# A change to a kernel

A Trainium2 kernel in Tile. Each change is traced through the code before it is run; then its result is given, and at the end why.

## The inputs

From the reference program:

~~~python
D_MODEL = 1024
BATCH = 1
SEQ = 1024
DEPTH = 1
SSM_GROUP = 16
SSM_WIDTH = D_MODEL // 2
SSM_GROUPS = SSM_WIDTH // SSM_GROUP
SSM_STATE = 64
CONV_WIDTH = D_MODEL
CONV_K = 3
D_FF = 4 * D_MODEL
NORM_EPS = 1e-6
DT_MIN = 1e-3
DT_MAX = 1e-1
SPLIT_SIZES = (SSM_WIDTH, CONV_WIDTH, CONV_WIDTH, CONV_WIDTH, D_MODEL, D_MODEL)
IN_COLS = sum(SPLIT_SIZES)
SPLIT_POINTS = tuple(int(v) for v in np.cumsum(SPLIT_SIZES)[:-1])
kernel_name = "hybrid_s5_shortconv_gated_block"
~~~

The reference program's inputs, by name, type and shape:

~~~text
x: float32 [1, 1024, 1024]
norm_mix_g: float32 [1, 1024]
w_in: float32 [1, 1024, 5632]
b_in: float32 [1, 5632]
lam_re: float32 [1, 32, 64]
lam_im: float32 [1, 32, 64]
log_dt: float32 [1, 32]
ssm_b_re: float32 [1, 32, 64, 16]
ssm_b_im: float32 [1, 32, 64, 16]
ssm_c_re: float32 [1, 32, 16, 64]
ssm_c_im: float32 [1, 32, 16, 64]
ssm_d: float32 [1, 512]
w_glu_a: float32 [1, 512, 1024]
w_glu_b: float32 [1, 512, 1024]
conv_w: float32 [1, 3, 1024]
conv_b: float32 [1, 1024]
w_conv_out: float32 [1, 1024, 1024]
w_out: float32 [1, 1024, 1024]
norm_mlp_g: float32 [1, 1024]
w_ff1: float32 [1, 1024, 4096]
w_ff2: float32 [1, 4096, 1024]
norm_final_g: float32 [1024]
~~~

## The kernel

This version passes the check below. Parts that the changes do not touch are left out, as marked.

~~~python
import math
from contextlib import ExitStack
import concourse.bass as bass
import concourse.tile as tile
from concourse import mybir
from concourse._compat import with_exitstack
from concourse.masks import make_identity
F32 = mybir.dt.float32
F32R = mybir.dt.float32r
I32 = mybir.dt.int32
AF = mybir.ActivationFunctionType
ALU = mybir.AluOpType
P = 128
D = 1024
S = 1024
HALF = 512
EPS = 1e-6
MAGIC = 12582912.0
NQ = 16
CH = 4
NC = S // CH
DFF = 4096
N_PLAIN = 4
N_GROUP = (32 - N_PLAIN) // 2
LAST = 256
PREPARE = 20.0
N_WARM = 9
BESIDE = {"u": 0.4, "val": 0.62, "cg": 0.25, "bg": 0.38, "co": 0.28, "gs": 0.5, "gc": 0.5, "glu": 0.3}
C_LRE, C_LIM, C_LDT, C_DSK, C_BIN, C_G1, C_G2, C_GF, C_CW, C_CB = 0, 16, 32, 48, 64, 108, 116, 124, 132, 156
N_PAR = 164
@with_exitstack
def block_kernel(ctx, tc, x_t, par, ssm, w_u, win, wco, wglu, wo, w1, w2, out):
    nc = tc.nc
    V, A, G, T = nc.vector, nc.scalar, nc.gpsimd, nc.tensor
    cpool = ctx.enter_context(tc.tile_pool(name="cpool", bufs=1))
    wpool = ctx.enter_context(tc.tile_pool(name="wpool", bufs=6))
    tpool = ctx.enter_context(tc.tile_pool(name="tpool", bufs=6))
    apool = ctx.enter_context(tc.tile_pool(name="apool", bufs=34))
    psum_ctx = ctx.enter_context(ExitStack())
    psum = psum_ctx.enter_context(tc.tile_pool(name="psum", bufs=8, space=bass.MemoryType.PSUM))
    def unit(name, dt=F32):
        return apool.tile([P, S], dt, tag="u", name=name)
    def half(name, dt=F32):
        return tpool.tile([P, HALF], dt, tag="t", name=name)
    def bank(name):
        return psum.tile([P, HALF], F32, tag="b", name=name)
    HS = [slice(0, HALF), slice(HALF, S)]
    pt = cpool.tile([P, N_PAR], F32, name="pt")
    ident = cpool.tile([P, P], F32, name="ident")
    ones32 = cpool.tile([P, P], F32, name="ones32")
    mhalf = cpool.tile([P, P], F32R, name="mhalf")
    def col(c):
        return pt[:, c:c + 1]
    stream = []
    raws, parts = {}, {}
    def w_load(n):
        if n < len(stream) and n not in raws:
            r = wpool.tile([P, 8, P], F32, tag="w", name=f"wr{n}")
            nc.sync.dma_start(r, stream[n])
            raws[n] = r
    def w_split(n):
        if n < len(stream):
            r = raws.pop(n)
            hi = wpool.tile([P, 8, P], F32R, tag="w", name=f"wh{n}")
            lo = wpool.tile([P, 8, P], F32R, tag="w", name=f"wl{n}")
            A.activation(hi, r, AF.Copy)
            V.tensor_sub(lo, r, hi.bitcast(F32))
            parts[n] = (hi, lo)
    beside = []
    clock = {"pe": 0.0, "credit": 0.0, "job": None}
    def start(gen):
        beside.append([gen, 0.0])
    def draw():
        moved = True
        while moved and clock["credit"] > 0:
            moved = False
            for item in list(beside):
                if item[1] > clock["pe"] or clock["credit"] <= 0:
                    continue
                moved = True
                took = next(item[0], None)
                if took is None:
                    beside.remove(item)
                elif took < 0:
                    item[1] = clock["pe"] - took
                else:
                    clock["credit"] -= took
        clock["credit"] = min(clock["credit"], 1.0)
    def drain():
        while beside:
            clock["pe"] += 1.0
            clock["credit"] = 1.0
            draw()
    def products(ps, w, idx, xs, cols, start=True, stop=True):
        wh, wl = w
        n = len(idx)
        for i, (j, (xh, xl)) in enumerate(zip(idx, xs)):
            T.matmul(ps, wh[:, j, :], xh[:, cols], start=start and i == 0, stop=False)
            T.matmul(ps, wh[:, j, :], xl[:, cols], start=False, stop=False)
            T.matmul(ps, wl[:, j, :], xh[:, cols], start=False, stop=stop and i == n - 1)
            t = 3 * 0.216 * (cols.stop - cols.start) / HALF
            clock["pe"] += t
            clock["credit"] += BESIDE.get(clock["job"], 0.0) * t
            if i % 4 == 3 or i == n - 1:
                draw()
# ... lines 106 to 154 left out
    spool = cvs.enter_context(tc.tile_pool(name="spool", bufs=1))
    swork = cvs.enter_context(tc.tile_pool(name="swork", bufs=12))
    xg = []
    sq = unit("sq")
    def add_square(k):
        if k == 0:
            A.activation(sq, xr[k], AF.Square)
        else:
            A.activation(xr[k], xr[k], AF.Square)
            V.tensor_add(sq, sq, xr[k])
    for k in range(8):
        xh, xl = unit(f"xh{k}", F32R), unit(f"xl{k}", F32R)
# ... lines 167 to 179 left out
    U = [None] * 4
    ut = [None] * 4
    def evac_u(b, ps):
        ut[b] = unit(f"ut{b}")
        for h in range(2):
            V.tensor_mul(ut[b][:, HS[h]], ps[h], rstd[:, HS[h]])
# ... lines 186 to 201 left out
    def sp(name, w=NQ):
        if name not in names:
            if name in ("th", "tl", "mags"):
                names[name] = spool.tile([P, w], F32, name=f"sp_{name}")
            else:
                o = scratch["used"]
                scratch["used"] = o + w
                names[name] = scratch["t"][:, o:o + w]
        return names[name]
    bc_raw = spool.tile([P, 4, NQ, 16], F32, name="bc_raw")
    bbr = spool.tile([P, NQ, 16], F32, name="bbr")
    bbi = spool.tile([P, NQ, 16], F32, name="bbi")
    asc_r = spool.tile([P, NQ, 5], F32, name="asc_r")
    asc_i = spool.tile([P, NQ, 5], F32, name="asc_i")
    dsc_r = spool.tile([P, NQ, 4], F32, name="dsc_r")
    dsc_i = spool.tile([P, NQ, 4], F32, name="dsc_i")
    iota = spool.tile([P, NC], F32, name="iota")
    Bk = spool.tile([P, 2, 2, P], F32, name="Bk")
    Vk2 = [spool.tile([P, 2, 2, 160], F32, name=f"Vk{i}") for i in range(2)]
    Mk2 = [spool.tile([P, 2, P], F32, name=f"Mk{i}") for i in range(2)]
    WT = spool.tile([P, 2, 2, P], F32, name="WT")
    def rint(dst, src):
        V.tensor_scalar(dst, src, MAGIC, MAGIC, op0=ALU.add, op1=ALU.subtract)
    class E:
        tensor_scalar = G.tensor_scalar
        tensor_copy = G.tensor_copy
        def scalar_tensor_tensor(out, a, scalar, b, op0, op1):
            t = sp("product", 2 * NQ)[:, :out.shape[1]]
            G.tensor_scalar(t, a, scalar, None, op0=op0)
            G.tensor_tensor(out, t, b, op=op1)
        def tensor_mul(out, a, b):
            G.tensor_tensor(out, a, b, op=ALU.mult)
        def tensor_add(out, a, b):
            G.tensor_tensor(out, a, b, op=ALU.add)
        def tensor_sub(out, a, b):
            G.tensor_tensor(out, a, b, op=ALU.subtract)
        def rint(out, a):
            G.tensor_scalar(out, a, MAGIC, MAGIC, op0=ALU.add, op1=ALU.subtract)
    def exp_into(dst, src, w, nm):
        x, k, r, p, k1 = (sp(f"e{nm}{i}", w) for i in range(5))
        i1, i2 = (sp(f"e{nm}{i}", w).bitcast(I32) for i in (5, 6))
# ... lines 243 to 260 left out
        ii = unit("iota_i").bitcast(I32)[:, :NC]
        G.iota(ii, pattern=[[1, NC]], base=0, channel_multiplier=0)
# ... lines 263 to 266 left out
        den, t3 = sp("den"), sp("t3")
# ... lines 268 to 280 left out
        t1, t2 = sp("t1"), sp("t2")
# ... lines 282 to 314 left out
        E.tensor_scalar(t1, k, 0.25, None, op0=ALU.mult)
        E.rint(t1, t1)
        E.scalar_tensor_tensor(m, t1, -4.0, k, op0=ALU.mult, op1=ALU.add)
        E.tensor_scalar(t1, m, 0.0, 2.0, op0=ALU.max, op1=ALU.mult)
# ... lines 319 to 374 left out
        E.tensor_scalar(t2, rh, c2l, None, op0=ALU.mult)
        E.scalar_tensor_tensor(t2, rl, 2.0 / math.pi, t2, op0=ALU.mult, op1=ALU.add)
        E.tensor_scalar(t1, rh, c2h, None, op0=ALU.mult)
# ... lines 378 to 383 left out
    def sh(name):
        return swork.tile([P, HALF], F32, tag="sh", name=name)
    def u_of(qq):
        return U[qq // 4][:, qq % 4, :]
# ... lines 388 to 423 left out
        V.tensor_scalar(f, a1, 0.25, None, op0=ALU.add)
# ... lines 425 to 429 left out
        A.activation(sn, a1, AF.Sin, scale=two_pi)
        A.activation(cs, f, AF.Sin, scale=two_pi)
# ... lines 432 to 469 left out
        yr, t2 = sh(f"yr{s}"), sh(f"t2{s}")
# ... lines 471 to 479 left out
        py = bank(f"psy{s}")
# ... lines 481 to 506 left out
    ssm_params()
    def inv_rms(ps, sums, nm):
        w = sums[0].shape[-1]
        n = w // P
# ... lines 511 to 522 left out
        V.scalar_tensor_tensor(y, z, 3.0, y, op0=ALU.subtract, op1=ALU.mult)
# ... lines 524 to 533 left out
        hi = t[:, 32:32 + n].bitcast(F32R)
# ... lines 535 to 537 left out
        for i, src in enumerate((hi.bitcast(F32), z)):
# ... lines 539 to 545 left out
        yield
        for i, d in enumerate(ds):
            T.matmul(ps, mhalf, d, start=i == 0, stop=i == 1)
        yield
    ps0 = [[bank(f"ps0_{e}_{h}") for h in range(2)] for e in range(3)]
    psr = [bank(f"psr{h}") for h in range(2)]
    rstd = unit("rstd")
    for i in range(N_WARM):
        T.matmul(psr[i % 2], mhalf, warm, start=True, stop=True)
    for k in range(8):
        xh, xl = xg[k]
        (wr, wh, wl), o = w0[k]
        if k == 6:
            steps = [inv_rms(psr[h], [sq[:, HS[h]]], f"r{h}") for h in range(2)]
            for g in steps:
                next(g)
        if k == 7:
            for h in range(2):
                next(steps[h])
                A.activation(rstd[:, HS[h]], psr[h], AF.Copy)
        for h in range(2):
            for e in range(3):
                wc = slice(o + e * P, o + (e + 1) * P)
                c = HS[h]
                T.matmul(ps0[e][h], wh[:, wc], xh[:, c], start=k == 0, stop=False)
                T.matmul(ps0[e][h], wh[:, wc], xl[:, c], start=False, stop=False)
                T.matmul(ps0[e][h], wl[:, wc], xh[:, c], start=False, stop=k == 7)
    w_split(0)
    w_load(2)
# ... lines 575 to 577 left out
    def ssm_z():
        for b in range(4):
            zt = late.tile([P, S], F32, tag="l", name=f"zt{b}")
            zv = zt.rearrange("p (c j) -> p j c", j=CH)
            for q in range(4):
                for j in range(CH):
                    o, i = zv[32 * q:32 * q + 32, j, :], U[b][32 * j:32 * j + 32, q, :]
                    if (q + j) % 2:
                        A.activation(o, i, AF.Copy, scale=0.5)
                    else:
                        V.tensor_scalar(o, i, 0.5, None, op0=ALU.mult)
                yield 0.4
            zh = late.tile([P, S], F32R, tag="l", name=f"zh{b}")
            zl = late.tile([P, S], F32R, tag="l", name=f"zl{b}")
            yield -2.0
            A.activation(zh, zt, AF.Copy)
            yield -2.0
            V.tensor_sub(zl, zt, zh.bitcast(F32))
# ... lines 596 to 598 left out
    Y = [None] * 8
    gs = [None] * 8
    merged = [None] * 8
    cur = {}
    late = None
    h = [None] * 8
    wo_w = []
    dram = ctx.enter_context(tc.tile_pool(name="dram", bufs=1, space=bass.MemoryType.DRAM))
    hd = [dram.tile([P, S], F32, tag=f"hd{i}", name=f"hd{i}") for i in range(8)]
    h2d = [dram.tile([P, S], F32, tag=f"h2d{i}", name=f"h2d{i}") for i in range(DFF // P)]
    def load_x(i):
        h[i] = late.tile([P, S], F32, tag="l", name=f"h{i}")
        nc.sync.dma_start(h[i], x_t[i * P:(i + 1) * P, :])
    def wtile(nm):
        return wpool.tile([P, 8, P], F32R, tag="w", name=nm)
    def raw_load(src, nm):
        r = wpool.tile([P, 8, P], F32, tag="w", name=f"r{nm}")
        nc.sync.dma_start(r, src)
        return r
    def cut(r, nm, mk):
        hi, lo = mk(f"h{nm}"), mk(f"l{nm}")
        A.activation(hi, r, AF.Copy)
        V.tensor_sub(lo, r, hi.bitcast(F32))
        return hi, lo
    wo_raw = {}
    def wo_load(i):
        if i < 8:
            r = unit(f"rwo{i}").rearrange("p (k m) -> p k m", k=8)
            nc.sync.dma_start(r, wo[i])
            wo_raw[i] = r
    def wo_cut(i):
        if i < 8:
            mk = lambda nm: unit(nm, F32R).rearrange("p (k m) -> p k m", k=8)
            wo_w.append(cut(wo_raw.pop(i), f"wo{i}", mk))
    def in_proj(n):
        ps = [bank(f"ps{n}_{i}") for i in range(2)]
        for i in range(2):
            products(ps[i], parts[n], range(8), xg, HS[i])
        return ps
    for n in range(n_main):
        job = order[n]
        k, i = job[0], job[1]
        clock["job"] = k
# ... lines 642 to 644 left out
        w = parts.get(n)
        if k == "glu" and i >= 2:
            wo_load(i - 2)
            if i > 2:
# ... lines 649 to 652 left out
        if k == "gs" and i == 1:
            drain()
            cvs.close()
            late = ctx.enter_context(tc.tile_pool(name="late", bufs=12))
            start(ssm_z())
        if k == "glu" and i == 0:
            drain()
        if k in base:
            ps = in_proj(n)
        elif k == "co":
            ps = []
            for ii in range(4):
                for hh in range(2):
                    p = bank(f"pc{n}_{ii}_{hh}")
                    products(p, w, [2 * ii, 2 * ii + 1], vg[2 * i:2 * i + 2], HS[hh])
                    o = 4 * job[2] + ii
                    if i == 0:
                        if hh == 0:
                            Y[o] = unit(f"Y{o}")
                        A.activation(Y[o][:, HS[hh]], p, AF.Copy)
                    else:
                        V.tensor_add(Y[o][:, HS[hh]], p, Y[o][:, HS[hh]])
        elif k == "glu":
            ps = []
            for hh in range(2):
                for ab in (1, 0):
                    p = bank(f"pg{n}_{ab}_{hh}")
                    products(p, w, range(4 * ab, 4 * ab + 4), zz, HS[hh])
                    ps.append(p)
        if k == "u":
            evac_u(i, ps)
            start(cut_u())
            start(ssm_step(0))
        elif k == "val":
            cur["v"] = []
            for hh in range(2):
                t, t2 = half(f"v1_{n}_{hh}"), half(f"v2_{n}_{hh}")
                V.tensor_mul(t, ps[hh], rstd[:, HS[hh]])
                A.activation(t2, t, AF.Identity, bias=col(C_BIN + base[k] + i))
                cur["v"].append(t2)
        elif k == "cg":
            vp = spool.tile([P, S + 2], F32, tag="vp", name=f"vp{i}")
# ... lines 695 to 727 left out
        elif k in ("gs", "gc"):
# ... lines 729 to 756 left out
    r2 = unit("r2")
    def wo_half(hh, after):
        c = HS[hh]
        for i in range(8):
            if hh == 0:
                wo_load(i + 6)
                wo_cut(i + 5)
            p = bank(f"pw{hh}_{i}")
            products(p, wo_w[i], range(8), merged, c)
            V.tensor_add(h[i][:, c], p, h[i][:, c])
            nc.gpsimd.dma_start(hd[i][:, c], h[i][:, c])
            if i == 0:
                A.activation(ssum[:, c], h[i][:, c], AF.Square)
            else:
                t = half(f"sq{hh}_{i}")
                A.activation(t, h[i][:, c], AF.Square)
                V.tensor_add(ssum[:, c], ssum[:, c], t)
            after(i)
    def rms_steps(hh):
        c = HS[hh]
        p = bank(f"pr2{hh}")
        g = inv_rms(p, [ssum[:, c]], f"n{hh}")
        next(g)
        yield
        next(g)
        A.activation(r2[:, c], p, AF.Copy)
        yield
    xop = {}
    def put(name, kb, src):
        if (name, kb // 2) not in xop:
            xop[name, kb // 2] = [unit(f"x{q}{name}{kb // 2}", F32R) for q in "hl"]
        o = slice((kb % 2) * HALF, (kb % 2 + 1) * HALF)
        hi, lo = (t[:, o] for t in xop[name, kb // 2])
        A.activation(hi, src, AF.Copy)
        low.append((lo, src, hi))
        lows(2)
    low = []
    def lows(keep=0):
        while len(low) > keep:
            lo, src, hi = low.pop(0)
            V.tensor_sub(lo, src, hi.bitcast(F32))
    def operand(name, kb):
        o = slice((kb % 2) * HALF, (kb % 2 + 1) * HALF)
        return [t[:, o] for t in xop[name, kb // 2]]
    def normed(k, hh):
        c = HS[hh]
        V.scalar_tensor_tensor(h[k][:, c], h[k][:, c], col(C_G2 + k), r2[:, c], op0=ALU.mult, op1=ALU.mult)
        put(f"B{1 + k // 4}{1 + hh}", k % 4, h[k][:, c])
    rms = {}
    def during_second(i):
        if i == 0:
            rms[0] = rms_steps(0)
            next(rms[0])
        elif i == 1:
            next(rms[0])
        elif i < 6:
            for k in ((0, 1), (4, 5), (2, 3), (6, 7))[i - 2]:
                normed(k, 0)
            if i == 5:
                lows()
        if i >= 4:
            plain_cut(i - 4)
    plain_w = []
    def plain_cut(i):
        if i < N_PLAIN and len(plain_w) == i:
            mk = wtile if i < 2 else lambda nm: unit(nm, F32R).rearrange("p (k m) -> p k m", k=8)
            plain_w.append(cut(raw_load(w1[i], f"p{i}"), f"p{i}", mk))
    def square_out(b, hh, r):
        f = half(f"f{b}_{hh}")
        V.tensor_mul(f, r, r)
        nc.gpsimd.dma_start(h2d[b][:, HS[hh]], f)
    def plain(b, hh, beside=None, mid=None):
        p = bank(f"pp{b}_{hh}")
        wh, wl = plain_w[b]
        for i, k in enumerate((0, 1, 4, 5, 2, 3, 6, 7)):
            xh, xl = operand(f"B{1 + k // 4}{1 + hh}", k % 4)
            T.matmul(p, wh[:, k, :], xh, start=i == 0, stop=False)
            T.matmul(p, wh[:, k, :], xl, start=False, stop=False)
            T.matmul(p, wl[:, k, :], xh, start=False, stop=i == 7)
            if i == 3 and mid:
                mid()
        if beside:
            beside()
        r = half(f"r{b}_{hh}")
        A.activation(r, p, AF.Relu)
        square_out(b, hh, r)
    wo_half(0, lambda i: None)
    wo_half(1, during_second)
    def ltile(nm, dt):
        return late.tile([P, S], dt, tag="l", name=nm).rearrange("p (a k m) -> p a k m", a=2, k=4)
    def utile(nm, dt):
        return unit(nm, dt).rearrange("p (a k m) -> p a k m", a=2, k=4)
    gw = {}
    def group_load(g):
        if g < N_GROUP:
            rs = []
            for j in range(2):
                r = wpool.tile([P, 8, P], F32, tag="w", name=f"g{g}_{j}")
                nc.sync.dma_start(r, w1[N_PLAIN + 2 * g + j])
                rs.append(r.rearrange("p (a k) m -> p a k m", a=2))
            gw[g] = {"raw": rs}
    def group_steps(g):
        if g >= N_GROUP:
            return
        (r0, r1), w = gw[g]["raw"], gw[g]
        def hi_of(nm, mk, src, n=2):
            hi = mk(f"gh{nm}{g}", F32R)
            A.activation(hi[:, :n], src, AF.Copy)
            return hi
        def lo_of(nm, mk, src, hi, n=2):
            lo = mk(f"gl{nm}{g}", F32R)
            V.tensor_sub(lo[:, :n], src, hi[:, :n].bitcast(F32))
            return lo
        t1 = utile(f"gs1_{g}", F32)
        V.tensor_add(t1[:, 0], r1[:, 0], r1[:, 1])
        V.tensor_add(t1[:, 1], t1[:, 0], r0[:, 0])
        h0 = hi_of("0", ltile, r0)
        yield
        h1 = hi_of("1", utile, t1)
        l0 = lo_of("0", ltile, r0, h0)
        w["P1"], w["P2"] = ((h0[:, i], l0[:, i]) for i in range(2))
        yield
        t2 = ltile(f"gs2_{g}", F32)
        V.tensor_add(t2[:, 0], t1[:, 1], r0[:, 1])
        V.tensor_add(t2[:, 1], r0[:, 0], r1[:, 0])
        l1 = lo_of("1", utile, t1, h1)
        w["P5"], w["P6"] = ((h1[:, i], l1[:, i]) for i in range(2))
        yield
        h2_ = hi_of("2", ltile, t2)
        yield
        l2 = lo_of("2", ltile, t2, h2_)
        w["P3"], w["P7"] = ((h2_[:, i], l2[:, i]) for i in range(2))
        h3 = hi_of("3", ltile, r1[:, 1:], 1)
        yield
        l3 = lo_of("3", ltile, r1[:, 1:], h3, 1)
        w["P4"] = (h3[:, 0], l3[:, 0])
    X_OF = {"P1": "B11", "P2": "B21", "P3": "B22", "P4": "t4", "P5": "t1", "P6": "n2", "P7": "t3"}
    def chain(p, g, name, first):
        wh, wl = gw[g][name]
        for kb in range(4):
            xh, xl = operand(X_OF[name], kb)
            T.matmul(p, wh[:, kb, :], xh, start=first and kb == 0, stop=False, skip_group_check=True)
            T.matmul(p, wh[:, kb, :], xl, start=False, stop=False, skip_group_check=True)
            T.matmul(p, wl[:, kb, :], xh, start=False, stop=kb == 3, skip_group_check=True)
    def sum_steps():
        for kb in range(4):
            t = half(f"t1_{kb}")
            V.tensor_sub(t, h[kb][:, HS[0]], h[kb][:, HS[1]])
            put("t1", kb, t)
            yield
        for kb in range(4):
            b11, b12 = (h[kb][:, HS[i]] for i in range(2))
            V.tensor_sub(b12, b12, h[kb + 4][:, HS[1]])
            V.tensor_sub(b11, b11, b12)
            put("n2", kb, b11)
            yield
        for kb in range(4):
            put("t3", kb, h[kb][:, HS[1]])
            b21 = h[kb + 4][:, HS[0]]
            V.tensor_sub(b21, b21, h[kb][:, HS[0]])
            put("t4", kb, b21)
            yield
        lows()
        yield
    sums = sum_steps()
    def some(n, *ks):
        def f():
            for k in ks:
                normed(k, 1)
            if ks and n:
                lows()
            for _ in range(n):
                next(sums, None)
        return f
    def rms_first():
        rms[1] = rms_steps(1)
        next(rms[1])
    def group_first():
        for _ in range(3):
            next(prep)
    group_load(0)
    prep = group_steps(0)
    plain(0, 0, group_first, rms_first)
    plain(1, 0, some(0, 0, 1, 4, 5), lambda: next(rms[1]))
    plain(2, 0, some(0, 2, 3, 6, 7))
    lows()
    plain(3, 0, some(3))
    plain(2, 1, some(3))
    plain(3, 1, some(2))
    group_load(1)
    plain(0, 1, some(2))
    seeds = [bank(f"seed{i}") for i in range(2)]
    for s in seeds:
        T.matmul(s, mhalf, operand("B11", 0)[0], start=True, stop=True)
    plain(1, 1, some(1))
    for _ in sums:
        pass
    prep0 = prep
    def finish_c21(g):
        r = half(f"r21_{g}")
        A.activation(r, seeds[g % 2], AF.Relu)
        square_out(N_PLAIN + 2 * g + 1, 0, r)
    def relu_square_out(b, hh, t):
        V.scalar_tensor_tensor(t, t, 0.0, t, op0=ALU.max, op1=ALU.mult)
        nc.gpsimd.dma_start(h2d[b][:, HS[hh]], t)
    n_slab = DFF // (4 * P)
    slab = {}
    raw2 = {}
    w2p = {}
    def slab_load(s):
        for c in range(4):
            t = unit(f"hr{s}_{c}")
            nc.sync.dma_start(t, h2d[4 * s + c])
            raw2[s, c] = t
    def slab_cut(s, c):
        t = raw2.pop((s, c))
        hi, lo = unit(f"fh{s}_{c}", F32R), unit(f"fl{s}_{c}", F32R)
        A.activation(hi, t, AF.Copy)
        V.tensor_sub(lo, t, hi.bitcast(F32))
        slab.setdefault(s, []).append((hi, lo))
    def w2_cut(n, mk):
        w2p[n] = cut(raw_load(w2[n], f"w2_{n}"), f"w2_{n}", mk)
    for g in range(N_GROUP):
        last_g = g == N_GROUP - 1
        b0 = N_PLAIN + 2 * g
        group_load(g + 2)
        if g == 0:
            for _ in prep0:
                pass
        prep = group_steps(g + 1)
        seed = seeds[g % 2]
        pa, pe = bank(f"pa{g}"), bank(f"pe{g}")
        chain(pa, g, "P1", True)
        A.activation(seed, pa, AF.Copy, scale=-1.0)
        next(prep, None)
        if g:
            chain(seeds[(g - 1) % 2], g - 1, "P4", False)
            finish_c21(g - 1)
        chain(pe, g, "P5", True)
        sv = late.tile([P, S], F32, tag="l", name=f"sv{g}")
        s5, v2 = (sv[:, c] for c in HS)
        A.activation(s5, pe, AF.Copy)
        next(prep, None)
        if last_g:
            slab_load(0)
        chain(pa, g, "P2", False)
        r = half(f"r11_{g}")
        A.activation(r, pa, AF.Relu)
        square_out(b0, 0, r)
        next(prep, None)
        if last_g:
            slab_cut(0, 0)
            slab_cut(0, 1)
        chain(seed, g, "P6", False)
        A.activation(v2, seed, AF.Copy)
        next(prep, None)
        if last_g:
            slab_cut(0, 2)
        chain(pe, g, "P3", False)
        t = half(f"c12_{g}")
        V.tensor_sub(t, pe, v2)
        relu_square_out(b0, 1, t)
        next(prep, None)
        if last_g:
            slab_cut(0, 3)
            w2_cut(0, wtile)
        chain(seed, g, "P7", False)
        t = half(f"c22_{g}")
        V.tensor_sub(t, seed, s5)
        relu_square_out(b0 + 1, 1, t)
        for _ in prep:
            pass
    chain(seeds[(N_GROUP - 1) % 2], N_GROUP - 1, "P4", False)
    finish_c21(N_GROUP - 1)
    h = []
    for e in range(8):
        t = late.tile([P, S], F32, tag="l", name=f"ha{e}")
        nc.sync.dma_start(t, hd[e])
        h.append(t)
    for s in range(n_slab - 1):
        slab_load(s + 1)
        for g in range(4):
            n = 4 * s + g
            if n + 1 < 4 * (n_slab - 1):
                w2_cut(n + 1, wtile)
            if s == n_slab - 2:
                mk = lambda nm: unit(nm, F32R).rearrange("p (k m) -> p k m", k=8)
                w2_cut(4 * (n_slab - 1) + g, mk)
            slab_cut(s + 1, g)
            for ii in range(2):
                e = 2 * g + ii
                for hh in range(2):
                    p = bank(f"pf{n}_{ii}_{hh}")
                    products(p, w2p[n], range(4 * ii, 4 * ii + 4), slab[s], HS[hh])
                    V.tensor_add(h[e][:, HS[hh]], p, h[e][:, HS[hh]])
    fw = [w2p[4 * (n_slab - 1) + g] for g in range(4)]
    xs = slab[n_slab - 1]
    def finish(c0, sums, hf):
        p = bank(f"pz{c0}")[:, :LAST]
        g = inv_rms(p, sums, f"z{c0}")
        yield
        next(g)
        yield
        yield
        next(g)
        for i in range(4):
            t = hf[i // 2][:, 2 * (i % 2):2 * (i % 2) + 2, :]
            V.tensor_mul(t, t, p.unsqueeze(1).to_broadcast([P, 2, LAST]))
            o = out[i * 2 * P:(i + 1) * 2 * P, c0:c0 + LAST]
            nc.sync.dma_start(o.rearrange("(e p) t -> p e t", p=P), t)
            if i % 2:
                yield
    pend = None
    for c0 in range(0, S, LAST):
        c = slice(c0, c0 + LAST)
        sums = unit(f"sums{c0}")[:, :LAST]
        hf = [unit(f"hf{c0}_{i}").rearrange("p (e t) -> p e t", e=4) for i in range(2)]
        squares = []
        for e in range(8):
            p = bank(f"pl{c0}_{e}")[:, :LAST]
            products(p, fw[e // 2], range(4 * (e % 2), 4 * (e % 2) + 4), xs, c)
            t = hf[e // 4][:, e % 4, :]
            V.tensor_add(t, p, h[e][:, c])
            sq_e = half(f"zs{c0}_{e}")[:, :LAST] if e else sums
            A.activation(sq_e, t, AF.Square)
            squares.append(sq_e)
            if e < 6:
                A.activation(t, t, AF.Copy, scale=col(C_GF + e))
            if e > 1:
                V.tensor_add(sums, sums, squares[e - 1])
            if pend:
                next(pend, None)
        for e in (6, 7):
            t = hf[1][:, e - 4, :]
            A.activation(t, t, AF.Copy, scale=col(C_GF + e))
        pend = finish(c0, [sums, squares[7]], hf)
    for _ in pend:
        pass
def _layout(x, norm_mix_g, w_in, b_in, lam_re, lam_im, log_dt, ssm_b_re, ssm_b_im, ssm_c_re, ssm_c_im,
            ssm_d, w_glu_a, w_glu_b, conv_w, conv_b, w_conv_out, w_out, norm_mlp_g, w_ff1, w_ff2,
# ... lines 1097 to 1100 left out
    def state(a):
        return a.reshape(NQ, 2, 64).transpose(1, 2, 0).reshape(P, NQ)
    def chan(a):
        return a.reshape(-1, P).T
    dt = np.broadcast_to(log_dt[0].reshape(NQ, 2).T[:, None, :], (2, 64, NQ)).reshape(P, NQ)
    dsk = np.broadcast_to(ssm_d[0].reshape(NQ, 32).T[None], (CH, 32, NQ)).reshape(P, NQ)
    par = np.concatenate(
        [state(lam_re[0]), state(lam_im[0]), dt, dsk, chan(b_in[0]), chan(norm_mix_g[0]), chan(norm_mlp_g[0]),
         chan(norm_final_g)] + [chan(conv_w[0, t]) for t in range(3)] + [chan(conv_b[0])], axis=1)
    b4 = [a[0].reshape(NQ, 2, 64, 16).transpose(1, 2, 0, 3).reshape(P, 256) for a in (ssm_b_re, ssm_b_im)]
    c4 = [a[0].reshape(NQ, 2, 16, 64).transpose(1, 3, 0, 2).reshape(P, 256) for a in (ssm_c_re, ssm_c_im)]
    def blocks(w):
        return c(w.reshape(w.shape[0] // P, P, w.shape[1] // P, P).transpose(2, 1, 0, 3))
    win = blocks(w_in[0])
    co = w_conv_out[0].reshape(4, 2, P, 2, 4, P).transpose(0, 3, 2, 4, 1, 5).reshape(8, P, 8, P)
    gl = np.stack([w_glu_a[0], w_glu_b[0]]).reshape(2, 4, P, 8, P).transpose(3, 2, 0, 1, 4).reshape(8, P, 8, P)
# ... lines 1117 to 1122 left out
def kernel(**inputs):
# ... lines 1124 to 1128 left out
    aps = {
        k: nc.dram_tensor(f"in_{k}", a.shape, mybir.dt.from_np(a.dtype), kind="ExternalInput").ap()
        for k, a in arrays.items()
    }
    out = nc.dram_tensor("out_t", (D, S), F32, kind="ExternalOutput").ap()
# ... lines 1134 to 1138 left out
~~~

## The check

Each version is built for the chip and then run in the instruction-level simulator with its race detector on. The run must end, and the outputs must be finite and agree with the reference within bounds. A version can fail by a data race, a semaphore race, a deadlock, NaN or inf, wrong values, a read of memory that it has not written, or a refusal by the build. The simulator fills memory that was never written with NaN and refuses most reads of bytes that still belong to an earlier tile. Tile gives a tile its slot at its first write; tiles of one tag take their slots in the order in which the code first writes them, while other ready work may be reordered; a deadlock over slots is found when the kernel is built. The race detector takes semaphore waits and drains, with what follows from them, as order. Queue order serves between TensorE's matmuls and transposes, except in the row-tile case below; on another engine it does not order a compute instruction's write after an earlier compute instruction's read, whatever the distance. It also counts as data races, when nothing orders them, two engines on one PSUM bank and 32-partition quadrant, reads included; two matmuls from different row tiles of one tiling mode into one bank and quadrant; and two Pool instructions in which different Q7 cores both read or both write the same 16 partitions, the cores being counted from each operand's start partition. A wait on an engine's compute instruction covers its earlier compute instructions. Most reads of SBUF or PSUM bytes last written under another tensor's name are refused, padding included.

## Change 1, to the kernel above

~~~diff
--- before.py
+++ after.py
@@ -22,12 +22,15 @@
 DFF = 4096
 N_PLAIN = 4
 N_GROUP = (32 - N_PLAIN) // 2
+FIRST_PLAIN = 32 - N_PLAIN
+N_CHUNK = 3
 LAST = 256
 PREPARE = 20.0
 N_WARM = 9
 BESIDE = {"u": 0.4, "val": 0.62, "cg": 0.25, "bg": 0.38, "co": 0.28, "gs": 0.5, "gc": 0.5, "glu": 0.3}
 C_LRE, C_LIM, C_LDT, C_DSK, C_BIN, C_G1, C_G2, C_GF, C_CW, C_CB = 0, 16, 32, 48, 64, 108, 116, 124, 132, 156
 N_PAR = 164
+X_OF = {"P1": "B11", "P5": "t1", "P2": "B21", "P6": "n2", "P3": "B22", "P7": "t3", "P4": "t4"}
 @with_exitstack
 def block_kernel(ctx, tc, x_t, par, ssm, w_u, win, wco, wglu, wo, w1, w2, out):
     nc = tc.nc
@@ -605,12 +608,18 @@
     wo_w = []
     dram = ctx.enter_context(tc.tile_pool(name="dram", bufs=1, space=bass.MemoryType.DRAM))
     hd = [dram.tile([P, S], F32, tag=f"hd{i}", name=f"hd{i}") for i in range(8)]
-    h2d = [dram.tile([P, S], F32, tag=f"h2d{i}", name=f"h2d{i}") for i in range(DFF // P)]
+    h2d = {i: dram.tile([P, S], F32, tag=f"h2d{i}", name=f"h2d{i}") for i in range(8 * N_CHUNK, DFF // P)}
+    xd = {
+        (q, nm): dram.tile([P, 4, HALF], F32, tag=f"xd{q}{nm}", name=f"xd{q}{nm}")
+        for q in range(N_CHUNK) for nm in X_OF.values()
+    }
     def load_x(i):
         h[i] = late.tile([P, S], F32, tag="l", name=f"h{i}")
         nc.sync.dma_start(h[i], x_t[i * P:(i + 1) * P, :])
     def wtile(nm):
         return wpool.tile([P, 8, P], F32R, tag="w", name=nm)
+    def blocks8(nm):
+        return unit(nm, F32R).rearrange("p (k m) -> p k m", k=8)
     def raw_load(src, nm):
         r = wpool.tile([P, 8, P], F32, tag="w", name=f"r{nm}")
         nc.sync.dma_start(r, src)
@@ -628,8 +637,7 @@
             wo_raw[i] = r
     def wo_cut(i):
         if i < 8:
-            mk = lambda nm: unit(nm, F32R).rearrange("p (k m) -> p k m", k=8)
-            wo_w.append(cut(wo_raw.pop(i), f"wo{i}", mk))
+            wo_w.append(cut(wo_raw.pop(i), f"wo{i}", blocks8))
     def in_proj(n):
         ps = [bank(f"ps{n}_{i}") for i in range(2)]
         for i in range(2):
@@ -819,8 +827,8 @@
     plain_w = []
     def plain_cut(i):
         if i < N_PLAIN and len(plain_w) == i:
-            mk = wtile if i < 2 else lambda nm: unit(nm, F32R).rearrange("p (k m) -> p k m", k=8)
-            plain_w.append(cut(raw_load(w1[i], f"p{i}"), f"p{i}", mk))
+            mk = wtile if i < 2 else blocks8
+            plain_w.append(cut(raw_load(w1[FIRST_PLAIN + i], f"p{i}"), f"p{i}", mk))
     def square_out(b, hh, r):
         f = half(f"f{b}_{hh}")
         V.tensor_mul(f, r, r)
@@ -839,62 +847,82 @@
             beside()
         r = half(f"r{b}_{hh}")
         A.activation(r, p, AF.Relu)
-        square_out(b, hh, r)
+        square_out(FIRST_PLAIN + b, hh, r)
     wo_half(0, lambda i: None)
     wo_half(1, during_second)
-    def ltile(nm, dt):
-        return late.tile([P, S], dt, tag="l", name=nm).rearrange("p (a k m) -> p a k m", a=2, k=4)
-    def utile(nm, dt):
-        return unit(nm, dt).rearrange("p (a k m) -> p a k m", a=2, k=4)
+    def four(t):
+        return t.rearrange("p (a k m) -> p a k m", a=2, k=4)
+    def l4(nm):
+        return four(late.tile([P, S], F32R, tag="l", name=nm))
+    def u4(nm):
+        return four(unit(nm, F32R))
     gw = {}
+    def rows_of(g):
+        if g < 2:
+            return 8 * N_CHUNK + 2 * g, 8 * N_CHUNK + 2 * g + 1
+        q, c = divmod(g - 2, 4)
+        return 8 * q + c, 8 * q + 4 + c
     def group_load(g):
+        if g >= N_GROUP + 4 * N_CHUNK:
+            return
         if g < N_GROUP:
-            rs = []
-            for j in range(2):
-                r = wpool.tile([P, 8, P], F32, tag="w", name=f"g{g}_{j}")
-                nc.sync.dma_start(r, w1[N_PLAIN + 2 * g + j])
-                rs.append(r.rearrange("p (a k) m -> p a k m", a=2))
-            gw[g] = {"raw": rs}
-    def group_steps(g):
-        if g >= N_GROUP:
-            return
+            srcs = [w1[b] for b in rows_of(g)]
+        else:
+            q, e = divmod(g - N_GROUP, 4)
+            srcs = [w2[4 * (2 * q + a) + e] for a in range(2)]
+        gw[g] = {"raw": [
+            raw_load(src, f"g{g}_{j}").rearrange("p (a k) m -> p a k m", a=2) for j, src in enumerate(srcs)
+        ]}
+    def w_parts(g):
         (r0, r1), w = gw[g]["raw"], gw[g]
-        def hi_of(nm, mk, src, n=2):
-            hi = mk(f"gh{nm}{g}", F32R)
-            A.activation(hi[:, :n], src, AF.Copy)
-            return hi
-        def lo_of(nm, mk, src, hi, n=2):
-            lo = mk(f"gl{nm}{g}", F32R)
-            V.tensor_sub(lo[:, :n], src, hi[:, :n].bitcast(F32))
-            return lo
-        t1 = utile(f"gs1_{g}", F32)
-        V.tensor_add(t1[:, 0], r1[:, 0], r1[:, 1])
-        V.tensor_add(t1[:, 1], t1[:, 0], r0[:, 0])
-        h0 = hi_of("0", ltile, r0)
-        yield
-        h1 = hi_of("1", utile, t1)
-        l0 = lo_of("0", ltile, r0, h0)
-        w["P1"], w["P2"] = ((h0[:, i], l0[:, i]) for i in range(2))
-        yield
-        t2 = ltile(f"gs2_{g}", F32)
-        V.tensor_add(t2[:, 0], t1[:, 1], r0[:, 1])
-        V.tensor_add(t2[:, 1], r0[:, 0], r1[:, 0])
-        l1 = lo_of("1", utile, t1, h1)
-        w["P5"], w["P6"] = ((h1[:, i], l1[:, i]) for i in range(2))
-        yield
-        h2_ = hi_of("2", ltile, t2)
-        yield
-        l2 = lo_of("2", ltile, t2, h2_)
-        w["P3"], w["P7"] = ((h2_[:, i], l2[:, i]) for i in range(2))
-        h3 = hi_of("3", ltile, r1[:, 1:], 1)
-        yield
-        l3 = lo_of("3", ltile, r1[:, 1:], h3, 1)
-        w["P4"] = (h3[:, 0], l3[:, 0])
-    X_OF = {"P1": "B11", "P2": "B21", "P3": "B22", "P4": "t4", "P5": "t1", "P6": "n2", "P7": "t3"}
+        second = g >= N_GROUP
+        a11, a22 = r0[:, 0], r1[:, 1]
+        a12, a21 = (r1[:, 0], r0[:, 1]) if second else (r0[:, 1], r1[:, 0])
+        full, single = (r1, a11) if second else (r0, a22)
+        src = {"0": full, "3": single}
+        of = {"1": ("P5", "P6"), "2": ("P3", "P7"), "0": ("P2", "P4") if second else ("P1", "P2"),
+              "3": ("P1",) if second else ("P4",)}
+        hi, lo = {}, {}
+        def tile_for(kind, nm):
+            if nm == "3":
+                return half(f"g{kind}3_{g}", F32R).rearrange("p (k m) -> p k m", k=4)
+            return (u4 if second and nm != "1" else l4)(f"g{kind}{nm}_{g}")
+        def sums(nm):
+            t = four(unit(f"gs{nm}_{g}")) if g == 0 else wpool.tile(
+                [P, 8, P], F32, tag="w", name=f"gs{nm}_{g}").rearrange("p (a k) m -> p a k m", a=2)
+            src[nm] = t
+            if nm == "1":
+                V.tensor_add(t[:, 0], a21, a22)
+                V.tensor_add(t[:, 1], t[:, 0], a11)
+            else:
+                V.tensor_add(t[:, 0], src["1"][:, 1], a12)
+                V.tensor_add(t[:, 1], a11, a21)
+        def high(nm):
+            hi[nm] = tile_for("h", nm)
+            A.activation(hi[nm], src[nm], AF.Copy)
+        def lower(nm):
+            lo[nm] = tile_for("l", nm)
+            V.tensor_sub(lo[nm], src[nm], hi[nm].bitcast(F32))
+            for i, name in enumerate(of[nm]):
+                w[name] = (hi[nm], lo[nm]) if nm == "3" else (hi[nm][:, i], lo[nm][:, i])
+        return sums, high, lower
+    def steps_of(g, plan):
+        for step in plan:
+            for what in step.split():
+                gw[g]["do"]["shl".index(what[0])](what[1])
+            yield
+    FIRST = ["s1 h0", "s2 h1 l0", "h2 l1", "l2"], ["", "", "h3", "l3"]
+    SECOND = ["", "", "", "s1 h3", "h1 l3", "l1"], ["s2 h0", "l0 h2", "l2"]
+    def group_steps(g, own):
+        if g >= N_GROUP + 4 * N_CHUNK:
+            return iter(())
+        if "do" not in gw[g]:
+            gw[g]["do"] = w_parts(g)
+        return steps_of(g, (SECOND if g >= N_GROUP else FIRST)[own])
     def chain(p, g, name, first):
         wh, wl = gw[g][name]
         for kb in range(4):
-            xh, xl = operand(X_OF[name], kb)
+            xh, xl = operand(X_OF[name], kb) if g < N_GROUP else operand2(g, X_OF[name], kb)
             T.matmul(p, wh[:, kb, :], xh, start=first and kb == 0, stop=False, skip_group_check=True)
             T.matmul(p, wh[:, kb, :], xl, start=False, stop=False, skip_group_check=True)
             T.matmul(p, wl[:, kb, :], xh, start=False, stop=kb == 3, skip_group_check=True)
@@ -932,10 +960,10 @@
         rms[1] = rms_steps(1)
         next(rms[1])
     def group_first():
-        for _ in range(3):
-            next(prep)
+        next(prep0)
+        next(prep0)
     group_load(0)
-    prep = group_steps(0)
+    prep0 = group_steps(0, 0)
     plain(0, 0, group_first, rms_first)
     plain(1, 0, some(0, 0, 1, 4, 5), lambda: next(rms[1]))
     plain(2, 0, some(0, 2, 3, 6, 7))
@@ -951,104 +979,211 @@
     plain(1, 1, some(1))
     for _ in sums:
         pass
-    prep0 = prep
-    def finish_c21(g):
-        r = half(f"r21_{g}")
-        A.activation(r, seeds[g % 2], AF.Relu)
-        square_out(N_PLAIN + 2 * g + 1, 0, r)
-    def relu_square_out(b, hh, t):
+    def relu_square(t):
         V.scalar_tensor_tensor(t, t, 0.0, t, op0=ALU.max, op1=ALU.mult)
-        nc.gpsimd.dma_start(h2d[b][:, HS[hh]], t)
     n_slab = DFF // (4 * P)
     slab = {}
     raw2 = {}
     w2p = {}
     def slab_load(s):
         for c in range(4):
-            t = unit(f"hr{s}_{c}")
-            nc.sync.dma_start(t, h2d[4 * s + c])
+            t = unit(f"fl{s}_{c}", F32R)
+            nc.sync.dma_start(t.bitcast(F32), h2d[4 * s + c])
             raw2[s, c] = t
     def slab_cut(s, c):
-        t = raw2.pop((s, c))
-        hi, lo = unit(f"fh{s}_{c}", F32R), unit(f"fl{s}_{c}", F32R)
-        A.activation(hi, t, AF.Copy)
-        V.tensor_sub(lo, t, hi.bitcast(F32))
+        hi, lo = unit(f"fh{s}_{c}", F32R), raw2.pop((s, c))
+        A.activation(hi, lo.bitcast(F32), AF.Copy)
+        V.tensor_sub(lo, lo.bitcast(F32), hi.bitcast(F32))
         slab.setdefault(s, []).append((hi, lo))
-    def w2_cut(n, mk):
+    def w2_cut(n, mk=wtile):
         w2p[n] = cut(raw_load(w2[n], f"w2_{n}"), f"w2_{n}", mk)
-    for g in range(N_GROUP):
-        last_g = g == N_GROUP - 1
-        b0 = N_PLAIN + 2 * g
-        group_load(g + 2)
-        if g == 0:
-            for _ in prep0:
-                pass
-        prep = group_steps(g + 1)
+    xq = {}
+    def x_load(q, name):
+        ts = []
+        for u in range(2):
+            t = unit(f"xl{q}{name}{u}", F32R)
+            nc.sync.dma_start(t.bitcast(F32), xd[q, name][:, 2 * u:2 * u + 2, :].rearrange("p k t -> p (k t)"))
+            ts.append(t)
+        xq[q, name] = ts
+    def x_cut(q, name):
+        ops = []
+        for u, t in enumerate(xq[q, name]):
+            hi = unit(f"xh{q}{name}{u}", F32R)
+            A.activation(hi, t.bitcast(F32), AF.Copy)
+            low.append((t, t.bitcast(F32), hi))
+            lows(1)
+            ops.append((hi, t))
+        lows()
+        xq[q, name] = ops
+    def operand2(g, name, kb):
+        return [t[:, (kb % 2) * HALF:(kb % 2 + 1) * HALF] for t in xq[(g - N_GROUP) // 4, name][kb // 2]]
+    def seven(g, after):
         seed = seeds[g % 2]
         pa, pe = bank(f"pa{g}"), bank(f"pe{g}")
         chain(pa, g, "P1", True)
         A.activation(seed, pa, AF.Copy, scale=-1.0)
-        next(prep, None)
-        if g:
-            chain(seeds[(g - 1) % 2], g - 1, "P4", False)
-            finish_c21(g - 1)
+        after(0)
+        if g not in (0, N_GROUP):
+            last_product(g - 1)
+        after(1)
         chain(pe, g, "P5", True)
-        sv = late.tile([P, S], F32, tag="l", name=f"sv{g}")
-        s5, v2 = (sv[:, c] for c in HS)
+        s5, v2 = half(f"s5_{g}"), half(f"v2_{g}")
         A.activation(s5, pe, AF.Copy)
-        next(prep, None)
-        if last_g:
-            slab_load(0)
+        after(2)
         chain(pa, g, "P2", False)
-        r = half(f"r11_{g}")
-        A.activation(r, pa, AF.Relu)
-        square_out(b0, 0, r)
-        next(prep, None)
-        if last_g:
-            slab_cut(0, 0)
-            slab_cut(0, 1)
+        done(g, "c11", pa, None)
+        after(3)
         chain(seed, g, "P6", False)
         A.activation(v2, seed, AF.Copy)
-        next(prep, None)
-        if last_g:
-            slab_cut(0, 2)
+        after(4)
         chain(pe, g, "P3", False)
-        t = half(f"c12_{g}")
-        V.tensor_sub(t, pe, v2)
-        relu_square_out(b0, 1, t)
-        next(prep, None)
-        if last_g:
-            slab_cut(0, 3)
-            w2_cut(0, wtile)
+        done(g, "c12", pe, v2)
+        after(5)
         chain(seed, g, "P7", False)
-        t = half(f"c22_{g}")
-        V.tensor_sub(t, seed, s5)
-        relu_square_out(b0 + 1, 1, t)
-        for _ in prep:
-            pass
-    chain(seeds[(N_GROUP - 1) % 2], N_GROUP - 1, "P4", False)
-    finish_c21(N_GROUP - 1)
+        done(g, "c22", seed, s5)
+        after(6)
+    def last_product(g):
+        chain(seeds[g % 2], g, "P4", False)
+        done(g, "c21", seeds[g % 2], None)
+    held = {}
+    def done(g, quad, ps, less):
+        i, hh = int(quad[1]) - 1, int(quad[2]) - 1
+        if g >= N_GROUP:
+            y = h[2 * ((g - N_GROUP) % 4) + i][:, HS[hh]]
+            V.tensor_add(y, ps, y)
+            if less is not None:
+                V.tensor_sub(y, y, less)
+            return
+        paired = g >= 2
+        q, c = divmod(g - 2, 4)
+        def out_of(name, t):
+            nc.gpsimd.dma_start(xd[q, name][:, c, :], t)
+        hold = held.setdefault(g, {})
+        if paired and quad == "c11":
+            hold.update({k: unit(f"hold{k}_{g}") for k in "a"})
+        elif paired and quad == "c12":
+            hold.update({k: unit(f"hold{k}_{g}") for k in "b"})
+        elif paired and quad == "c22":
+            hold.update({k: unit(f"hold{k}_{g}") for k in "c"})
+        if paired and quad != "c21":
+            t = hold[{"c11": "a", "c12": "a", "c22": "c"}[quad]][:, HS[1 if quad == "c12" else 0]]
+        else:
+            t = half(f"{quad}_{g}")
+        if less is None:
+            r = half(f"r{quad}_{g}")
+            A.activation(r, ps, AF.Relu)
+            V.tensor_mul(t, r, r)
+        else:
+            V.tensor_sub(t, ps, less)
+            relu_square(t)
+        if not paired:
+            nc.gpsimd.dma_start(h2d[rows_of(g)[i]][:, HS[hh]], t)
+            return
+        if quad != "c12":
+            out_of(f"B{quad[1:]}", t)
+        if quad == "c12":
+            t1 = hold["b"][:, HS[0]]
+            V.tensor_sub(t1, hold["a"][:, HS[0]], t)
+            out_of("t1", t1)
+        elif quad == "c22":
+            t3, n2 = hold["b"][:, HS[1]], hold["c"][:, HS[1]]
+            V.tensor_sub(t3, hold["a"][:, HS[1]], t)
+            out_of("t3", t3)
+            V.tensor_sub(n2, hold["a"][:, HS[0]], t3)
+            out_of("n2", n2)
+        elif quad == "c21":
+            t4 = half(f"t4_{g}")
+            V.tensor_sub(t4, t, hold["c"][:, HS[1]])
+            out_of("t4", t4)
+    plain_slab = 2 * N_CHUNK
+    for g in range(N_GROUP):
+        last_g = g == N_GROUP - 1
+        if g == 0:
+            for _ in prep0:
+                pass
+        preps = [group_steps(g, 1), group_steps(g + 1, 0) if not last_g else iter(())]
+        def after(i):
+            for prep in preps:
+                next(prep, None)
+            if i == 4 and g + 2 < N_GROUP:
+                group_load(g + 2)
+            if last_g:
+                if i == 2:
+                    slab_load(plain_slab)
+                elif 3 <= i:
+                    slab_cut(plain_slab, i - 3)
+                if i == 4:
+                    w2_cut(4 * plain_slab)
+        seven(g, after)
+    last_product(N_GROUP - 1)
     h = []
     for e in range(8):
         t = late.tile([P, S], F32, tag="l", name=f"ha{e}")
         nc.sync.dma_start(t, hd[e])
         h.append(t)
-    for s in range(n_slab - 1):
-        slab_load(s + 1)
-        for g in range(4):
-            n = 4 * s + g
-            if n + 1 < 4 * (n_slab - 1):
-                w2_cut(n + 1, wtile)
-            if s == n_slab - 2:
-                mk = lambda nm: unit(nm, F32R).rearrange("p (k m) -> p k m", k=8)
-                w2_cut(4 * (n_slab - 1) + g, mk)
-            slab_cut(s + 1, g)
-            for ii in range(2):
-                e = 2 * g + ii
-                for hh in range(2):
-                    p = bank(f"pf{n}_{ii}_{hh}")
-                    products(p, w2p[n], range(4 * ii, 4 * ii + 4), slab[s], HS[hh])
-                    V.tensor_add(h[e][:, HS[hh]], p, h[e][:, HS[hh]])
+    names_x = list(X_OF.values())
+    g0 = N_GROUP
+    for j in range(16):
+        n, ii, hh = 4 * plain_slab + j // 4, (j // 2) % 2, j % 2
+        if j % 4 == 0 and j < 12:
+            w2_cut(n + 1)
+        if j == 9:
+            group_load(g0)
+            prep = group_steps(g0, 0)
+        e = 2 * (j // 4) + ii
+        p = bank(f"pf{n}_{ii}_{hh}")
+        products(p, w2p[n], range(4 * ii, 4 * ii + 4), slab[plain_slab], HS[hh])
+        V.tensor_add(h[e][:, HS[hh]], p, h[e][:, HS[hh]])
+        if j % 2 and j < 12:
+            x_load(0, names_x[j // 2])
+            if j > 1:
+                x_cut(0, names_x[j // 2 - 1])
+        if j >= 10:
+            next(prep, None)
+    group_load(g0 + 1)
+    for g in range(g0, g0 + 4 * N_CHUNK):
+        q, e = divmod(g - g0, 4)
+        final = g == g0 + 4 * N_CHUNK - 1
+        preps = [group_steps(g, 1), group_steps(g + 1, 0)]
+        def after(i):
+            if e == 0:
+                if q == 0:
+                    if i == 0:
+                        x_cut(0, "t3")
+                        x_load(0, "t4")
+                    elif i == 2:
+                        x_cut(0, "t4")
+                elif i == 0:
+                    x_cut(q, "B22")
+                elif i == 1:
+                    x_load(q, "t4")
+                elif i == 2:
+                    x_cut(q, "t3")
+                elif i == 4:
+                    x_cut(q, "t4")
+            if e == 3 and not final:
+                if i != 1:
+                    x_load(q + 1, names_x[max(i - 1, 0)])
+                if i >= 3:
+                    x_cut(q + 1, names_x[i - 3])
+            if final:
+                if i == 0:
+                    slab_load(n_slab - 1)
+                    for k in range(4):
+                        n = 4 * (n_slab - 1) + k
+                        w2p[n] = raw_load(w2[n], f"w2_{n}")
+                elif i >= 2:
+                    if i < 6:
+                        slab_cut(n_slab - 1, i - 2)
+                    if i > 2:
+                        n = 4 * (n_slab - 1) + i - 3
+                        w2p[n] = cut(w2p[n], f"w2_{n}", blocks8)
+            for prep in preps:
+                next(prep, None)
+            if i == 6:
+                group_load(g + 2)
+        seven(g, after)
+    last_product(g0 + 4 * N_CHUNK - 1)
     fw = [w2p[4 * (n_slab - 1) + g] for g in range(4)]
     xs = slab[n_slab - 1]
     def finish(c0, sums, hf):
~~~

### Trace

1. The hunks, in the diff's order.
 - Constants: `FIRST_PLAIN` = 28, `N_CHUNK` = 3, and `X_OF` moved to module level.
 - DRAM: `h2d` keeps keys 24..31. New `xd[q, nm]` has 3 × 7 tiles of [P, 4, 512].
 - `blocks8` replaces the lambdas. `plain_cut` and `plain` now take rows 28..31.
 - `group_load`, `w_parts` and `steps_of` re-plan the weight sums: late (tag "l", 12 slots), wpool (tag "w", 6), tpool (tag "t", 6), apool (tag "u", 34).
 - `slab_load` and `slab_cut` work in place. `x_load` and `x_cut` bring xd back.
 - `seven`, `done` and `last_product` serve groups 0..13 (w1) and 14..25 (w2).
 - A middle loop of 16 trips covers slab 6. The last group also loads slab 7 and four w2 blocks.

2. Is the seven-product algebra still right? `t[:,0]` = a21+a22, `t[:,1]` adds a11; the second pair is that plus a12, and a11+a21. With t1 = B11−B12, t3 = B12−B22, n2 = B11−t3 and t4 = B21−n2, `pe − v2` = P5+P3+P1−P6 = a11·B12 + a12·B22. The other quadrants also reduce to A·B. For w2, `r0` and `r1` hold the two contraction slabs, so a12 = `r1[:,0]` and a21 = `r0[:,1]`, as the code sets. The `of` map agrees. Closed.

3. Rows and xd writers. `rows_of`: g = 0, 1 give 24..27; g = 2 gives 0, 4; g = 7 gives q = 1, c = 1, rows 9, 13; g = 13 gives q = 2, c = 3, rows 19, 23. The plain rows are 28..31. All 32 rows are covered once, and xd is written for c = 0..3 in each q. B11, t1, B22, t3 and n2 come in `done` of g itself, B21 and t4 in `last_product(g)`. `hold["a"]` is written in c11 and c12 before t1, t3 and n2 read it. Every xd byte is written before `x_load`.

4. Tag "u" in the first half. Seven operand names take 4 tiles each, 28 in all. `hold` adds 3 per group, with `c` surviving into the next group. That is at most about 32 of 34. Just before it, at `plain(1, 1, some(1))`, 32 operand tiles and `gs1_0`, `gs2_0` make 34, and B12's four free up once that plain's matmuls end. Fits.

5. Tags "l" and "t" in the first half. Each group writes h0, h1, l0, h2, l1, l2 to late: 6 for g and 6 for g+1, exactly 12. While the eight h tiles live, `group_first` takes only two steps: h0, h1, l0, three more. tpool holds s5, gh3, gl3 and v2 beside short-lived r, t and t4; the long ones leave room for the others to turn over. Closed.

6. Tag "w" in the first half, six slots. At group g: r1 of g (until `l3` at i = 3), two raws of g+1, gs1 and gs2 of g+1, which is 5. `group_load(g + 2)` comes at i = 4, when r1 of g and both sums are done with. Closed by `if i == 4 and g + 2 < N_GROUP`.

7. Middle loop. `w2_cut` at j = 0, 4, 8 prepares 25, 26, 27. At j = 9 `group_load(14)` takes two slots beside the pairs of 26 and 27: 6. At j = 13 s1 of group 14 comes in after 26 is released: 5. Then `group_load(15)` and `s2` bring raws 2+2 and sums 2: 6, since 27 is finished. "u" has slab 6 (8) plus x tiles up to 22 = 30. Fits.

8. Second half, "w", a middle trip g = 20. Before i = 0: raws of 20 (2), gs1_20 (1), raws of 21 (2). i = 0 runs `s2 h0`: gs2_20 makes 6. After l0, h2 and l2 at i = 2, raws, gs1 and gs2 of 20 fall free; gs1_21 is written at i = 3. `group_load(22)` at i = 6 brings the count to 5 again. It fits, with no slot to spare.

9. Second half, "u". 28 x tiles, plus h0, l0, h2, l2 of g, and h0, l0 of g−1 until P4. At g = 17 loads of the next chunk follow the release of each operand (B11 after P1, and so on); counts stay at 32 or below. Operands are cut before use: B22 of q = 1 at i = 0, t3 at i = 2, t4 at i = 4. Closed.

10. Last trip, g = 25. `group_load(26)` returned at once, so "w" holds raws `g25_0`, `g25_1` and gs1_25: 3 live. In `after(0)` the `if final:` block runs first: `w2p[n] = raw_load(w2[n], f"w2_{n}")` for n = 28..31, four tiles of tag "w". Only afterwards does `for prep in preps: next(prep, None)` run "s2 h0". So 3 + 4 = 7 tiles against 6 slots, before gs2_25 asks for one more.

11. Can the three live ones be released without `s2`? `V.tensor_add(t[:, 0], src["1"][:, 1], a12)` reads gs1_25 and r1; `V.tensor_add(t[:, 1], a11, a21)` reads r0. With `second` true, a11 and a21 lie in r0 and a12 in r1. All three last until s2, whose output gs2_25 is first written after the raw of 31 in tag order. Those three slots therefore cannot serve raw 31.

12. Can one of raws 28, 29, 30 be released instead? Their only reader is `cut(w2p[n], f"w2_{n}", blocks8)`, at i = 3 onwards. Its hi tile is `unit`, tag "u". In that tag's order gh2_25 (step "l0 h2", i = 1) comes earlier, and `A.activation(hi[nm], src[nm], AF.Copy)` for it reads gs2_25. So: raw 31 waits for the cut of a raw; the cut's hi tile waits for the first write of gh2_25; gh2_25 waits for gs2_25; gs2_25 waits for raw 31's turn in tag "w". The cycle is closed whatever else gets reordered.

13. Remaining places. `slab_cut` subtracts in place over identical bytes after hi was read from them, and the matmul operands lie in SBUF as F32R written by VectorE. PSUM: two seeds plus pa and pe, within eight banks, and accumulation into `seed` after a ScalarE write relies on bits set by the opening mhalf matmul, which `start=True` in other banks does not clear (the Trainium skill's PSUM page: a first_mm clears its own bank only). `V.tensor_add(y, ps, y)` has one PSUM input. No fault there.

14. Weighing: arithmetic, rows, PSUM and the "u", "l" and "t" counts hold. The one fault is the "w" tag in the final group: four raw loads put ahead of `s2`, with three tiles pinned by it in a pool of six. It follows from the order of first writes, so it holds on every schedule. A slot deadlock is to be expected when the kernel is built, before any value is computed.

Verdict before the run: it deadlocks (chance of passing: 5 in 100).

### Result

The version deadlocked.

~~~text
DeadlockException: Deadlock detected!
Tile rw2_31_10327 (needed by I-10328, InstDMACopy from kernel.py::625) is waiting for a slot of tag 'w' of pool 'wpool' (bufs=6); all of that tag's slots are held by gs1_25_10246, rg25_0_10175, rg25_1_10177, rw2_28_10321, rw2_29_10323, rw2_30_10325.
If the tiles on a line above must be live at the same time, raise bufs= for their tag or give some of them another tag.
  line 1269, in kernel: with tile.TileContext(nc) as tc, tc.manual_schedule():
~~~

## Trying a fix

Steps 10 to 12 found it. The waiting `rw2_31_10327` is step 11's raw 31; the six holders are that step's `gs1_25_10246`, `rg25_0_10175`, `rg25_1_10177` and step 12's `rw2_28_10321`, `rw2_29_10323`, `rw2_30_10325`. The loads have to follow `s2`.

~~~diff
--- before.py
+++ after.py
@@ -1170,7 +1170,4 @@
                 if i == 0:
                     slab_load(n_slab - 1)
-                    for k in range(4):
-                        n = 4 * (n_slab - 1) + k
-                        w2p[n] = raw_load(w2[n], f"w2_{n}")
                 elif i >= 2:
                     if i < 6:
@@ -1181,4 +1178,8 @@
             for prep in preps:
                 next(prep, None)
+            if final and i == 0:
+                for k in range(4):
+                    n = 4 * (n_slab - 1) + k
+                    w2p[n] = raw_load(w2[n], f"w2_{n}")
             if i == 6:
                 group_load(g + 2)
~~~

Now `s2 h0` runs first, with four tiles of tag "w". After `s2`, `gs1_25` and `rg25_0` have no reader left, so `rg25_1`, `gs2_25` and raws 28 to 31 make exactly six. Tag "u" keeps its order and peaks near 31 of 34 in this group. The zero margin in "w" is tolerable; the larger risk is a fault in the values or races of the second half, which the build's stop may have hidden. Chance of passing: 84 in 100.

The patched version passed the check.

The run confirms that loading the four raws behind `s2 h0` clears the deadlock and that no second fault lay behind it; the patched version was not run on a chip. The patch cures the fault and adds no wait beyond the slot order. It gives up only issuing these loads ahead of that step. By the same count, loading at i = 1 or 2, before the first cut at i = 3, would also do; tag "w" has no spare slot here.

## Why change 1 failed

The deciding rule comes from the check's terms: tiles of one tag are first written in code order, so a step whose output comes later in the tag cannot release slots to an earlier load. Before the change no sums lay in tag "w", and each raw of w2 was cut as soon as it was loaded, so no such cycle could form.

On a chip. The build stops while the instructions are being ordered, so no program exists and nothing reaches a chip.

The trace in hindsight. The verdict before the run was right, and steps 10 to 12 decided it.

Step 13 is false in "the matmul operands lie in SBUF as F32R written by VectorE": only the low parts are; `A.activation(hi, lo.bitcast(F32), AF.Copy)` writes the high ones on ScalarE. It does not bear on the result.

Step 14 says the "u", "l" and "t" counts hold, but "l" and "t" were counted for the first half only. The patched version, which passed, keeps those lines, so the doubt is settled.

To carry over. When loads into a shared tag are put ahead of a step whose output takes a slot of that tag or that must run before their readers, count the slots still pinned by tiles which that later step reads, and follow whether a reader of the new loads can run before it.
